# A change to a kernel

A Trainium2 kernel in raw Bass. Each change is traced through the code before it is run; then its result is given, and at the end why.

## The inputs

From the reference program:

~~~python
D_MODEL = 1024
BATCH = 1
SEQ = 512
DEPTH = 1
A_HEADS = 4
A_HEAD_DIM = 128
IDX_HEADS = 8
IDX_DIM = 64
TOPK_MAX = 256
B_HEADS = 4
B_KEY_DIM = 128
B_VAL_DIM = 128
B_CHUNK = 64
C_HEADS = 4
C_Q_RANK = 384
C_KV_RANK = 256
C_NOPE = 128
C_ROPE = 64
C_V = 128
ROPE_THETA = 10000.0
REL_BUCKETS = 32
REL_MAX_DIST = 128
D_FF = -(-8 * D_MODEL // (3 * 256)) * 256
QBLOCK = 128
EPS = 1e-6
N_BRANCH = 3
NEG_BIG = -1e30
LB_FLOOR = 1e-30
A_WIDTH = A_HEADS * A_HEAD_DIM
B_WIDTH = B_HEADS * B_VAL_DIM
C_WIDTH = C_HEADS * C_V
IN_SPLITS = (A_HEADS * A_HEAD_DIM, A_HEAD_DIM, A_HEAD_DIM,
             IDX_HEADS * IDX_DIM, IDX_DIM, IDX_HEADS,
             B_HEADS * B_KEY_DIM, B_HEADS * B_KEY_DIM,
             B_HEADS * B_VAL_DIM, B_HEADS * B_VAL_DIM,
             C_Q_RANK, C_KV_RANK, C_ROPE,
             N_BRANCH * D_MODEL)
IN_COLS = sum(IN_SPLITS)
ATTN_WIDTH = 512
N_HEADS = 8
HEAD_DIM = 64
N_KV_GROUPS = 2
HEADS_PER_GROUP = N_HEADS // N_KV_GROUPS
def setup_inputs(seed=0):
    out = dict(first_inputs(seed))
    for name, value in second_inputs(seed + 1).items():
        if name != "x":
            out[name + "_2"] = value
    return out
def setup_inputs(seed=0):
    import zlib
    import numpy as np
    out = dict(_drawn_inputs(seed))
    spreads = {}
    factors = {'mla_q_norm': 8.0,
     'mla_kv_norm': 8.0,
     'hgrn_out_norm': 8.0,
     'attn_norm': 4.16,
     'ffn_norm': 5.251,
     'final_norm': 2.828,
     'b_ada_2': 8.0,
     'norm_g_2': 8.0,
     'q_norm_g_2': 8.0,
     'k_cmp_norm_g_2': 8.0,
     'k_slc_norm_g_2': 8.0,
     'k_win_norm_g_2': 8.0,
     'cmp_pos_k_2': 8.0,
     'cmp_pos_v_2': 8.0,
     'cmp_w1_k_2': 5.345,
     'cmp_w2_k_2': 5.165,
     'ssm_a_re_2': 64.0,
     'ssm_a_im_2': 64.0,
     'ssm_log_dt_2': 64.0,
     'ssm_b_re_2': 64.0,
     'ssm_b_im_2': 64.0,
     'ssm_c_re_2': 64.0,
     'ssm_c_im_2': 64.0,
     'glu_w_2': 3.237,
     'glu_b_2': 180.244}
    for name, (base, spread) in spreads.items():
        noise = np.random.default_rng([zlib.crc32(name.encode()), seed]).standard_normal(out[name].shape)
        drawn = base * np.exp(spread * noise) if base else spread * noise
        out[name] = __import__('jax').numpy.asarray(drawn.astype(out[name].dtype))
    for name, factor in factors.items():
        out[name] = (out[name] * factor).astype(out[name].dtype)
    return out
~~~

## The kernel

This version passes the check below. Parts that the changes do not touch are left out, as marked.

~~~python
import itertools
import math
import numpy as np
from concourse import mybir
F32 = mybir.dt.float32
I32 = mybir.dt.int32
BF16 = mybir.dt.bfloat16
F32R = mybir.dt.float32r
ALU = mybir.AluOpType
ACT = mybir.ActivationFunctionType
AX = mybir.AxisListType
P = 128
# ... lines 13 to 15 left out
KD = D // P
# ... lines 17 to 19 left out
CHUNK = 2048
SLOTS = 4
PIECE = 1024
PIECES = 4
# ... lines 24 to 26 left out
NCMP = (T - 32) // 16 + 1
# ... lines 28 to 109 left out
assert sum(k for _, k in PLACES) == len(BESIDE)
# ... lines 111 to 118 left out
    return sum(k for _, k in PLACES[:i])
def width(parts):
# ... lines 121 to 126 left out
    beside = {f"rows1_{n}": [tile, tile] for n in ("bi0", "bi1")}
# ... lines 128 to 132 left out
    for i, (n, _) in enumerate(BESIDE):
# ... lines 134 to 158 left out
    at = {n: i for i, (n, _) in enumerate(plan())}
# ... lines 160 to 238 left out
SMALL = {"g_attn": 8, "g_ffn": 8, "g_final": 8, "g_cq": 3, "g_ckv": 2, "g_ob": 1, "g_2": 8, "b_ada": 24, "c2": 8,
         "glu_b": 4, "ssm_d": 16, "rel": 16, "rel_before": 16, "rel_last": 16, "g_q": 64, "g_kc": 64, "g_ks": 64, "g_kw": 64, "pos_k": 32, "w2_k": 128,
         "pos_v": 32, "w2_v": 128, "a_re": 16, "a_im": 16, "log_dt": 16}
CONST = {"ident": P, "ones": P, "misc": 4, "causal": P, "level": (LEVELS + 1) * P, "reset": T, "time": STEPS_N, "same": 32, "invf": 32,
         "cos2": P, "sin2": P, "cmp_neg": NT * CSLOT, "cmp_ok": NT * CSLOT, "least": 1}
def offsets(sizes):
    at, out = 0, {}
# ... lines 246 to 251 left out
        self.count, self.known, self.named = {}, known, {}
# ... lines 253 to 258 left out
    def at(self, name):
        return self.known[name] if self.known is not None else 1
def two_blocks_kernel(nc, wstream, ssm, xT, consts, small, pos_row, pos_col, pos_key, gated, outT, known):
    tally = Tally(known)
    up, at = tally.up, tally.at
# ... lines 264 to 270 left out
    heads = sb("heads", PIECES * PIECE)
# ... lines 272 to 274 left out
    rows = sb("rows", 24 * P)
# ... lines 276 to 281 left out
    chosen = sb("chosen", NT * (NT + 1) // 2 * P, BF16)
# ... lines 283 to 285 left out
    stat = sb("stat", 512)
# ... lines 287 to 289 left out
    ring_r, h_r, wide_r = rounded("ring", SLOTS * CHUNK), rounded("h_sb", KD * T), rounded("wide", 5760)
    heads_r, x_r = rounded("heads", PIECES * PIECE), rounded("x_sb", KD * T)
    work_r, tiles_r = rounded("work", 4608), rounded("tiles", 22 * T)
    X = x_sb[:, :].rearrange("p (k t) -> p k t", k=KD)
    H = h_sb[:, :].rearrange("p (k t) -> p k t", k=KD)
    TL = tiles[:, :].rearrange("p (k t) -> p k t", k=22)
    ROW = rows[:, 0:NT * 712].rearrange("p (n c) -> p n c", n=NT)
    coff, _ = offsets(CONST)
    soff, _ = offsets(SMALL)
# ... lines 299 to 306 left out
    score = nc.alloc_psum_tensor("score", [P, 4 * T], F32)
    sums_ = nc.alloc_psum_tensor("sum", [P, 2 * T], F32)
    U = [nc.alloc_psum_tensor(f"turn{i}", [P, T], F32) for i in range(2)]
    S = [score[:, z * T:(z + 1) * T] for z in range(2)]
    G = [sums_[:, T:2 * T], score[:, 2 * T:3 * T], score[:, 3 * T:4 * T]]
    O = [sums_[:, 0:T]]
    PAIR = [score[:, 0:2 * T], score[:, 2 * T:4 * T]]
    OUT = [sums_[:, 0:T], sums_[:, T:2 * T]]
    def part(t, a, n, **shape):
        v = t[:, a:a + n]
        return v.rearrange("p (k t) -> p k t", **shape) if shape else v
# ... lines 318 to 336 left out
    EIGHTHS = [(key, o) for key in range(NT) for o in range(8)]
    BIAS_BANKS = [[S[0], S[1]], [U[0], U[1]]]
# ... lines 339 to 354 left out
    def upto(n):
        return n * (n + 1) // 2 * P
    H_HEAD = part(wide_r, 0, KD * T, k=KD)
    H_REST = h_r[:, :].rearrange("p (k t) -> p k t", k=KD)
# ... lines 359 to 362 left out
    XG_HEAD = [part(probs_r, z * T, T) for z in range(4)] + [part(wide_r, (8 + z) * T, T) for z in range(2)]
# ... lines 364 to 382 left out
    KT2 = part(rows, 0, 4 * T, k=4)
# ... lines 384 to 389 left out
    KC2, KCB, VB = part(rows, 2688, 256, k=2), part(rows, 2944, 128, k=2), TL[:, 0, :]
# ... lines 391 to 415 left out
    WIDE_HEAD = H_REST
    WIDE_REST = [TL_REST[:, 6 + k if k < 4 else k - 2, :] for k in range(KD)]
# ... lines 418 to 432 left out
    CK = [v.rearrange("p (j a c) -> p j a c", j=16, a=STEP + 1) for v in (part(rows, 0, 2560), part(heads, 0, 2560))]
# ... lines 434 to 441 left out
    SC = {n: stat[:, 240 + 16 * i:256 + 16 * i] for i, n in enumerate(
# ... lines 443 to 447 left out
    gain_in, first_in, const_in, small_in, pos_in, x_in = sem("gain_in"), sem("first_in"), sem("const_in"), sem("small_in"), sem("pos_in"), [sem(f"x{i}_in") for i in range(4)]
    slot_in = [sem(f"slot{i}_in") for i in range(SLOTS)]
    gemm_full, gemm_done = sem("gemm_full"), sem("gemm_done")
    score_full, score_done = sem("score_full"), sem("score_done")
    turn_full, turn_done = sem("turn_full"), sem("turn_done")
    sum_full, sum_done = sem("sum_full"), sem("sum_done")
# ... lines 454 to 457 left out
    act_step, dve_step, pool_step = sem("act_step"), sem("dve_step"), sem("pool_step")
# ... lines 459 to 463 left out
    pieces, piece_of = [], {}
    for n_, parts_ in plan():
# ... lines 466 to 471 left out
    def chunk(name, t=ring):
        i = chunk_at[name]
        return t[:, (i % SLOTS) * CHUNK:(i % SLOTS) * CHUNK + chunks[i][1]]
    WOUT2 = piece_of["wout2_0"][0][0]
    def head_piece(p):
        return heads_r[:, p % PIECES * PIECE:p % PIECES * PIECE + pieces[p][2]]
# ... lines 478 to 498 left out
    with block:
        @block.sync
        def _(sp):
            sp.dma_start(sml[:, 0:KD], small[:, 0:KD]).then_inc(gain_in, 16)
            sp.dma_start(x_sb[:, 0:2 * T], xT[:, 0:2 * T]).then_inc(x_in[0], 16)
            for i, (name, cols) in enumerate(chunks):
# ... lines 505 to 515 left out
                if name == "rows2_s":
                    sp.wait_ge(gemm_full, at("full sums final 1"))
# ... lines 518 to 531 left out
                if name == "rows2_w":
                    sp.wait_ge(gemm_done, at("have u"))
# ... lines 534 to 547 left out
            for j in range(4, KD):
                sp.wait_ge(turn_done, at(f"added out {j}"))
# ... lines 550 to 552 left out
        def _(pe):
            seen, sums = set(), [0]
# ... lines 555 to 560 left out
            def gemm_bank():
                n = tally.count.get("gemm_full", 0)
                if n >= 3:
                    pe.wait_ge(gemm_done, n - 2)
# ... lines 565 to 571 left out
            def turn_bank():
                n = tally.count.get("turn_full", 0)
                if n >= 2:
# ... lines 575 to 577 left out
                    else:
                        pe.wait_ge(turn_done, n - 1 - others)
                return U[n % 2]
            def sum_bank():
                n = sums[0]
                sums[0] += 1
                if n >= 1:
                    pe.wait_ge(sum_done, n)
                return O[0]
            def product(out, pairs, ready=None):
                for i, (l, r) in enumerate(pairs):
                    if ready:
                        pe.wait_ge(ready[0], at(ready[1][i]))
                    mm = pe.matmul(out, l, r, start=(i == 0), stop=(i == len(pairs) - 1))
                return mm
            split_seen = set()
            def triple(out, name, c, n, ah, ar, start, stop, last=False, moving=False):
                p, c0, _ = [v for v in piece_of[name] if v[1] <= c][-1]
                if p not in split_seen:
                    split_seen.add(p)
                    pe.wait_ge(dve_step, at(f"split {p}"))
# ... lines 599 to 607 left out
            def split_tile(out, name, c, acts, ready=None, halves=False):
                n = len(acts)
                for k, (ah, ar) in enumerate(acts):
                    if ready:
                        pe.wait_ge(dve_step, at(ready[k]))
# ... lines 613 to 646 left out
            def run(units, n=None):
                for _ in (units if n is None else itertools.islice(units, n)):
                    pass
# ... lines 650 to 675 left out
            def square_sums(name, sums, ready, tiles_=range(NT)):
                b = gemm_bank()
                pe.wait_ge(dve_step, at(ready))
                for z, src in enumerate(sums):
                    for i, n in enumerate(tiles_):
# ... lines 681 to 683 left out
                up(gemm_full, f"full sums {name}")
            def spread(name, i=0, s=slice(0, T)):
                b = turn_bank()
# ... lines 687 to 694 stand in the diff
                        if k == KD - 1:
                            yield mm
            def turn(name, blocks, ready):
                b = turn_bank()
                pe.wait_ge(*ready)
                for src, r, dst in blocks:
# ... lines 701 to 707 stand in the diff
                    if i < last:
                        n, h = items[i]
                        cols = (n + 1) * P
                        b = score_bank()
                        pairs = [(q[:, n * P:(n + 1) * P], k[:, 0:cols]) for q, k in zip(query(h), key(h))]
                        for j, (l, r) in enumerate(pairs):
                            mm = pe.matmul(b[:, 0:cols], l, r, start=(j == 0), stop=False)
                        if masked is None:
                            mm = pe.matmul(b[:, n * P:cols], ident_b[:, :], causal_b[:, :], start=False, stop=True)
                        else:
                            mm = pe.matmul(b[:, 0:cols], ident_b[:, :], masked(n), start=False, stop=True)
                        mm.then_inc(score_full, 1)
                        up(score_full, f"full {name} score {i}")
                    if 1 <= i <= last:
                        n, h = items[i - 1]
                        b = turn_bank()
                        pe.wait_ge(score_done, at(f"{name} probs {i - 1}"))
                        for j in range(n + 1):
                            mm = pe.transpose(b[:, j * P:(j + 1) * P],
                                              probs[:, (i - 1) % 2 * T + j * P:(i - 1) % 2 * T + (j + 1) * P], ident)
                        mm.then_inc(turn_full, 1)
# ... lines 729 to 739 stand in the diff
                        up(sum_full, f"{name} summed {i - 2}")
                    if beside is not None:
                        beside(i)
                    if i >= 3 and items[i - 3][1] == heads - 1:
                        n = items[i - 3][0]
                        turn(f"{name} o {n}", [(work[:, j * P:(j + 1) * P], P, j * P) for j in range(4)],
                             (sum_done, at(f"{name} o {n}")))
            def rows_out(name, cols, acts, w, kt, used):
                for n in range(NT):
                    b = gemm_bank()
                    product(b[:, 0:cols], [(acts(k)[:, n * P:(n + 1) * P], w(k)) for k in range(kt)]).then_inc(gemm_full, 1)
# ... lines 751 to 758 stand in the diff
            pe.wait_ge(first_in, 16)
            square_sums("attn", [H[:, 0, :]], "summed attn")
            units = split_units("proj1", PROJ1, raw, first=1, last=2)
            run(units, 2)
            spread("attn")
            run(units)
            run(split_rows("rows1_av", 200, raw))
            run(split_units("proj1", PROJ1, acts1, first=2, ready=[f"split attn {k}" for k in range(KD)]))
            pe.wait_ge(const_in, 16)
            units = split_units("proj1b", PROJ1B, acts1)
            pe.wait_ge(gemm_done, at("tile ik 0"))
            pe.wait_ge(turn_done, tally.count["turn_full"])
# ... lines 771 to 782 left out
            units = itertools.chain(*[split_rows(f"rows1_bi{z}", 256, acts1) for z in range(2)], split_units("proj1g", PROJ1G, acts1),
# ... lines 784 to 790 left out
            for h in range(4):
                q, k = TL[:, 9 + h, :], TL[:, h, :]
                pe.wait_ge(gemm_done, at("tile bq 3"))
                pe.wait_ge(act_step, at("keys rec"))
                def blocks(name, pairs, ready):
                    b = turn_bank()
                    if ready is not None:
                        pe.wait_ge(dve_step, at(ready))
                    for j, (l, r) in enumerate(pairs):
                        mm = pe.matmul(b[:, j * P:(j + 1) * P], l, r, start=True, stop=True)
                    mm.then_inc(turn_full, 1)
                    up(turn_full, name)
# ... lines 803 to 814 left out
                pe.wait_ge(turn_done, at(f"rec weights {h}"))
                pe.wait_ge(gemm_done, at("have bi"))
# ... lines 817 to 826 left out
            pe.wait_ge(turn_done, at("ckvT"))
# ... lines 828 to 850 left out
            pe.wait_ge(turn_done, at("qpeT"))
            pe.wait_ge(gemm_done, at("have vc"))
# ... lines 853 to 858 left out
            for i, (key, o) in enumerate(EIGHTHS):
                if i == 0:
                    pe.wait_ge(score_done, tally.count["score_full"])
                elif i == 1:
                    pe.wait_ge(turn_done, tally.count["turn_full"])
                else:
                    pe.wait_ge(bias_done, i - 1)
                for g in range(4 * o, 4 * o + 4):
                    by = STEP_OF[g % 4]
                    pe.wait_ge(*{"act": (act_step, at(f"signs {i} {g}") if by == "act" else 0), "dve": (dve_step, at(f"steps {i}")),
# ... lines 869 to 875 left out
                        mm = pe.matmul(dst[:, :, g % 4 * 16:g % 4 * 16 + 16], l, REL[by == "act"].rearrange("p (z c) -> p z c", z=3),
                                       start=True, stop=True)
                    mm.then_inc({"act": signs_used, "dve": steps_used, "pool": pool_used}[by], 1)
# ... lines 879 to 886 stand in the diff
                b = turn_bank()
                first = branch[2 - b_]
                split_product(b[:, :], f"up_{u // 4}", u % 4 * 4 * P, [(OUT_HEAD[first + k], TL_REST[:, first + k, :]) for k in range(4)],
                              None if j else [f"split out {first + k}" for k in range(4)]).then_inc(turn_full, 1)
                up(turn_full)
                if u % 4 == 3:
                    tally.named[f"used up_{u // 4}"] = tally.count["turn_full"]
            acts = [(XG_HEAD[k], H_REST[:, k, :]) for k in range(KD)]
            mixed = [(H_HEAD[:, k, :], TL_REST[:, MIX[k], :]) for k in range(KD)]
            for j in range(8):
                b = turn_bank()
                split_product(b[:, :], f"wout_{j // 2}", j % 2 * KD * P, mixed,
                              None if j else [f"split mixed {k}" for k in range(KD)]).then_inc(turn_full, 1)
# ... lines 900 to 902 left out
            outs = [gemm_bank(), turn_bank()]
# ... lines 904 to 909 left out
            pe.wait_ge(dve_step, at("summed ffn"))
# ... lines 911 to 914 left out
            for j in range(1, NFF):
                b = gemm_bank()
                split_product(b[:, :], f"ff_{j}", 0, acts).then_inc(gemm_full, 1)
# ... lines 918 to 924 left out
                split_product(b[:, :], f"ff_{j}", KD * P, acts).then_inc(turn_full, 1)
# ... lines 926 to 928 left out
            def split_down(out, j, z):
                for k in range(11):
                    i = 11 * z + k
                    if j == 0:
                        pe.wait_ge(dve_step, at(f"split hidden {i}"))
# ... lines 934 to 955 left out
            pe.wait_ge(dve_step, at("ada summed"))
# ... lines 957 to 970 left out
            def u_half(j, hf):
                b = gemm_bank()
                w = have(f"proj2_{j // 2}").rearrange("p (c k n) -> p c k n", c=2, k=KD)
                product(b[:, HALVES[hf]], [(w[:, j % 2, k, :], H[:, k, HALVES[hf]]) for k in range(KD)],
                        None if j else (act_step, [f"normed block2 {k} {hf}" for k in range(KD)])).then_inc(gemm_full, 1)
# ... lines 976 to 979 left out
            units = itertools.chain(*[row_units(f"rows2_{n}", width(parts), H) for n, parts in ROWS2], first)
# ... lines 981 to 1022 left out
            for b4 in range(5):
                if b4 < 4:
                    for z in range(2):
                        b = turn_bank()
                        pe.wait_ge(gemm_done, at(f"in weights {z} {b4}"))
# ... lines 1028 to 1037 left out
                if b4 >= 1:
                    i = b4 - 1
                    b = O[0]
                    pe.wait_ge(*((y_done, i) if i else (sum_done, sums[0])))
# ... lines 1042 to 1052 left out
            def compress(kv):
                b = gemm_bank()
                pe.wait_ge(dve_step, at(f"blocks {kv}"))
                for i in range(2):
                    w = have(f"cmp_{kv}{i}").rearrange("p (l n) -> p l n", n=256)
                    for l in range(8):
                        mm = pe.matmul(b[0:2 * NCMP, 0:256], CB[kv][:, 8 * i + l, :], w[:, l, :], start=(i + l == 0), stop=(8 * i + l == 15))
                    mm.then_inc(gemm_full if i else cmp_used, 1)
                    up(gemm_full if i else cmp_used, f"used cmp_{kv}{i}")
                    yield
# ... lines 1063 to 1075 stand in the diff
                b = gemm_bank()
                product(b[:, :], [(w[:, k, j * P:(j + 1) * P], Y_BY_STEP[k]) for k in range(4)]).then_inc(gemm_full, 1)
                up(gemm_full)
                if j == 1:
# ... lines 1080 to 1084 left out
            compressing = compress("v")
# ... lines 1086 to 1090 left out
            def hidden_out(kv):
                b = turn_bank()
                pe.wait_ge(turn_done, at(f"hidden T {kv}"))
# ... lines 1094 to 1101 left out
            def compressed_scores():
                pe.wait_ge(turn_done, at("kcT"))
# ... lines 1104 to 1117 left out
            def compressed_sums(n):
                b = turn_bank()
                pe.wait_ge(turn_done, at(f"cmp probsT {n // 2}"))
# ... lines 1121 to 1125 left out
            def pair_scores(p):
                a_, n, hs = ROUNDS[p]
                cols = (n + 1) * P
                if p == 0:
                    pe.wait_ge(turn_done, at("qrT 3"))
                elif p == 1:
                    pe.wait_ge(gemm_done, at("hidden v"))
                elif p == CMP_AT + 1:
                    pe.wait_ge(dve_step, at("cmp masked"))
# ... lines 1135 to 1158 left out
            def pair_sums(p, q, first):
# ... lines 1160 to 1162 left out
                if h % 4 == 0:
                    if i < 8:
                        pe.wait_ge(*((y_done, 4) if i == 0 else (gemm_done, at("hidden v"))))
                    else:
                        pe.wait_ge(sum_done, at(f"pair o {i - 5}"))
                pe.wait_ge(turn_act if p in BY_ACT and first else turn_done, at(f"pair probsT {p} {first}"))
# ... lines 1169 to 1175 left out
            def wide_half(e, first):
                for k in range(4, KD) if first else range(4):
                    if first and e == 0:
                        pe.wait_ge(dve_step, at(f"split ssm {k - 4}"))
# ... lines 1180 to 1183 left out
            for p in range(len(ROUNDS) + 2):
                if p == CMP_AT:
                    compressed_scores()
                if p < len(ROUNDS):
                    pair_scores(p)
                if p >= 2:
# ... lines 1190 to 1203 stand in the diff
                    compressed_sums(CMP_SUMS.index(p))
                if p in ATT_TURNS:
                    turn_attention(ATT_TURNS.index(p))
# ... lines 1207 to 1215 left out
            for n in range(NT):
                pe.wait_ge(dve_step, at(f"split late {n}"))
# ... lines 1218 to 1220 left out
            acts = [(WIDE_HEAD[:, k, :], WIDE_REST[k]) for k in range(KD)]
            for j in range(4, 8):
                split_product(turn_bank()[:, :], f"wout2_{j // 2}", j % 2 * KD * P, acts).then_inc(turn_full, 1)
                up(turn_full)
        @block.scalar
        def _(act):
            def step(ins, name=None, sem_=act_step):
                n = up(sem_, name)
                ins.then_inc(sem_, 1)
                act.wait_ge(sem_, n)
# ... lines 1231 to 1237 left out
            def attention_exp(name, heads, logits=None, beside=None):
                for i in range(NT * heads):
# ... lines 1240 to 1242 left out
                    if i >= 2:
                        act.wait_ge(turn_full, at(f"full {name} turn {i - 2}"))
                    if h == 0 and n >= 2:
                        act.wait_ge(sum_done, at(f"{name} o {n - 2}"))
# ... lines 1247 to 1264 left out
            def head(name, dst, src):
                step(act.activation(dst, src, ACT.Identity), f"head {name}")
            def square(name, dst, src, scale=1.0):
                step(act.activation(dst, src, ACT.Square, scale=scale), f"squared {name}")
            def sums_out(name, n=NT):
                step(act.activation(SC["c"][:, 0:1], con("misc")[:, 1:2], ACT.Sqrt))
                k = drained[0]
                drained[0] += 1
                act.wait_ge(gemm_full, k + 1)
# ... lines 1274 to 1279 stand in the diff
                    act.wait_ge(x_in[k // 2], 16)
# ... lines 1281 to 1286 stand in the diff
            act.wait_ge(small_in, 16)
            dest = {"iq": 0, "ik": 4, "bf": 5, "bq": 9, "aq": 13, "ak": 17, "bg": 18}
            scales = {"bq": P ** -0.5, "aq": P ** -0.5, "bg": 0.5}
# ... lines 1290 to 1293 left out
            units = project(PROJ1)
# ... lines 1295 to 1299 left out
            for k in range(KD):
                act.wait_ge(dve_step, at(f"normed attn {k}"))
# ... lines 1302 to 1305 left out
            act.wait_ge(dve_step, at("rstd attn"))
            for n in range(NT):
                drain(ROW[:, n, 0:200], "have av" if n == NT - 1 else None, scale=ROOT[:, n:n + 1], cols=200)
# ... lines 1309 to 1312 left out
            units = project(PROJ1B)
# ... lines 1314 to 1340 left out
            def drains1():
                for z in range(2):
                    for n in range(NT):
                        drain(ROW[:, n, 200 + 256 * z:456 + 256 * z], "have bi" if (z, n) == (1, NT - 1) else None, cols=256)
# ... lines 1345 to 1376 left out
            units, ended = drains1(), [0]
            def drains(upto):
# ... lines 1379 to 1448 left out
            def signs(i):
                key, o = EIGHTHS[i]
# ... lines 1451 to 1591 left out
            units = drains2()
# ... lines 1593 to 1626 left out
            def hidden(kv):
                drain(HROW(kv)[0:2 * NCMP, :], f"hidden {kv}", func=ACT.Gelu_apprx_tanh, cols=256, rows_=2 * NCMP)
            hidden("k")
            for j in range(4):
                drain(H[:, 4 + j, :], f"glu {j}", func=ACT.Tanh, scale=0.5, bias=GLUB[:, j:j + 1])
# ... lines 1632 to 1637 left out
            def attention_head(n):
                act.wait_ge(dve_step, at(f"attn T {n}"))
                head(f"attn T {n}", WIDE_HEAD[:, 0:4, n * P:(n + 1) * P], TL[:, 6:10, n * P:(n + 1) * P])
            def second_turned(p):
                act.wait_ge(turn_full, at(f"full pair turn {p} 1"))
                if p >= 2:
                    act.wait_ge(sum_full, at(f"pair summed {ENDS[p - 2]}"))
                step(act.activation(PROBT(p, 1), U[(at(f"full pair turn {p} 1") - 1) % 2][:, 0:(ROUNDS[p][1] + 1) * P], ACT.Identity),
                     f"pair probsT {p} 1", turn_act)
            for p, (a_, n, hs) in enumerate(ROUNDS):
                act.wait_ge(dve_step, at(f"pair max {p}"))
                if p >= 2:
                    act.wait_ge(turn_full, at(f"full pair turn {p - 2} {bank_turns(p - 2)[-1][0]}"))
                for q, h in enumerate(hs):
                    i, c = item(p, q), 8 + p % 2 * 4 + q
                    if h % 4 == 0 and i >= 16:
                        act.wait_ge(sum_done, at(f"pair o {i - 13}"))
# ... lines 1655 to 1666 left out
                if p in WOUT2_HEADS:
                    if p == WOUT2_HEADS[0]:
                        act.wait_ge(turn_done, at("cmp added 3"))
# ... lines 1670 to 1676 left out
        def _(dve):
            def step(ins, name=None, sem_=dve_step):
                n = up(sem_, name)
                ins.then_inc(sem_, 1)
                dve.wait_ge(sem_, n)
            turned = [0]
            def split(name, x, head, rest):
                dve.wait_ge(act_step, at(f"head {name}"))
                tt(rest, x, head.bitcast(F32), ALU.subtract, f"split {name}")
            rested = [0]
            def weight_rests(n=1, upto=None):
                for p in range(rested[0], rested[0] + n if upto is None else upto):
                    name, c, cols = pieces[p]
                    dve.wait_ge(act_step, at(f"head {p}"))
# ... lines 1691 to 1715 left out
            def rms_scale(name, gain, heads, before=None):
                dve.wait_ge(act_step, at(f"root {name}"))
                dve.wait_ge(gemm_done, at(f"mean {name}"))
# ... lines 1719 to 1728 left out
            def add_squares(name, k, acc, x, last):
                dve.wait_ge(act_step, at(f"squared {name} {k}"))
                tt(acc, acc, x, ALU.add, last)
            def take_turn(name, dst, scalar=None, cols=T, rows_=P, view=None, eng=None):
                n = turned[0]
                turned[0] += 1
                dve.wait_ge(turn_full, n + 1)
                src = U[n % 2][0:rows_, 0:cols]
                if view is not None:
                    src = view(src)
                if scalar is None:
                    ins = dve.tensor_copy(dst, src)
                else:
                    ins = dve.tensor_scalar(dst, src, scalar, None, ALU.mult)
                step(ins, name, turn_done)
            def attention_max(name, heads, finish, take_o=None, biased=None, beside=None):
                items = [(n, h) for n in range(NT) for h in range(heads)]
                last = len(items)
                for i in range(last + 3):
# ... lines 1748 to 1761 left out
                    if 1 <= i <= last:
                        n, h = items[i - 1]
                        if i - 1 >= 2:
                            dve.wait_ge(sum_full, at(f"{name} summed {i - 3}"))
# ... lines 1766 to 1780 left out
            def sum_out(fill, write):
                dve.wait_ge(sum_full, at(fill))
                write(O[0])
            def probs_over_sums(name, dst, heads):
                def finish(n):
                    last = (n + 1) * heads - 1
                    dve.wait_ge(score_done, at(f"{name} probs {last}"))
                    r = stat[:, 16 + (n % 2) * 8:16 + (n % 2) * 8 + heads]
# ... lines 1789 to 1795 stand in the diff
                    step(dve.tensor_tensor(dst(n).rearrange("p (h d) -> p h d", h=heads), o3, rb, ALU.mult),
                         f"{name} o {n}", sum_done)
                return finish
            def o_to_tiles(name, first):
                def take(n):
# ... lines 1801 to 1815 stand in the diff
            rms_scale("attn", lambda k: sm("g_attn")[:, k:k + 1], X_HEAD, before=lambda: weight_rests(2))
            weight_rests(2)
            dve.wait_ge(gemm_done, at("have av"))
            tt(ROW[:, :, 128:136], ROW[:, :, 128:136], ROOT.unsqueeze(2).broadcast_to([P, NT, 8]), ALU.mult)
# ... lines 1820 to 1848 left out
            for i in range(TOPK // 8):
# ... lines 1850 to 1852 left out
                if i == 4:
                    dve.wait_ge(act_step, at("rec ln"))
# ... lines 1855 to 1858 left out
            dve.wait_ge(act_step, at("rec floor"))
# ... lines 1860 to 1867 left out
            dve.wait_ge(gemm_done, at("tile bq 3"))
            dve.wait_ge(act_step, at("keys rec"))
# ... lines 1870 to 1875 left out
            def rec_cross(h):
                dve.wait_ge(act_step, at(f"rec ends {h}"))
# ... lines 1878 to 1883 left out
            def rec_mean(h):
                r = stat[:, 32 + h:48:4]
                dve.wait_ge(act_step, at(f"squared rec {h}"))
# ... lines 1887 to 1895 left out
            for h in range(4):
# ... lines 1897 to 1920 left out
                for l in range(LEVELS):
# ... lines 1922 to 1924 left out
                    dve.wait_ge(act_step, at(f"rec e {h} {l}"))
# ... lines 1926 to 1933 left out
                    if h == 1 and l < 4:
                        dve.wait_ge(gemm_done, at(f"tanh bg {l}"))
# ... lines 1936 to 1938 left out
                    if (h, l) == (2, 5):
                        dve.wait_ge(act_step, at("squared latents"))
# ... lines 1941 to 1976 left out
            dve.wait_ge(act_step, at("trig"))
# ... lines 1978 to 2028 left out
            def steps(i):
                key, o = EIGHTHS[i]
# ... lines 2031 to 2036 left out
            for i, (key, o) in enumerate(EIGHTHS):
# ... lines 2038 to 2041 left out
                for n in range(key, NT, 2):
                    lo, count = upto(n) + key * P + 16 * o, min(2, NT - n)
                    parts_ = BIAS_BANKS[i % 2][(n - key) // 2].rearrange("p (e c) -> p e c", e=2)[:, 0:count, 0:192]
                    parts_ = parts_.rearrange("p e (z t h) -> p e h t z", z=3, h=4)
# ... lines 2046 to 2060 left out
            attention_max("dsa", 4, probs_over_sums("dsa", lambda n: work[:, 0:T], 4), o_to_tiles("dsa", 13), biased, beside=beside_dsa)
# ... lines 2062 to 2203 left out
            def fold_out_weights():
                t1, t2, c0, c1 = cols32("t1"), cols32("t2"), CK[0][:, :, 0, :], CK[1][:, :, 0, :]
# ... lines 2206 to 2225 left out
            def squares_final(k):
                if k == 1:
                    dve.wait_ge(act_step, at("squared block2 0"))
# ... lines 2229 to 2242 left out
            def last_summed(hf):
                s = HALVES[hf]
                for z, name in enumerate(("final", "block2")):
                    dve.wait_ge(act_step, at(f"squared {name} 7 {hf}"))
                    tt(SQ[z][:, s], SQ[z][:, s], SQ[4 + z][:, s], ALU.add, f"summed final 7 {hf}" if z else None)
            def half_rstd(hf):
                s = slice(2 * hf, 2 * hf + 2)
                mean, mean2, root, root2 = MEANS[:, 0, s], MEANS[:, 1, s], ROOT[:, s], ROOT2[:, s]
                dve.wait_ge(act_step, at(f"root final {hf}"))
                dve.wait_ge(gemm_done, at(f"mean final {hf}"))
# ... lines 2253 to 2257 left out
                dve.wait_ge(act_step, at(f"root block2 {hf}"))
# ... lines 2259 to 2310 left out
            for b in range(4):
                s_, c_, t1, wr, wi = SSM("sin", b), SSM("cos", b), SSM("t1"), SSM("wr"), SSM("wi")
                sr, si = SSM("sr", b), SSM("si", b)
                dve.wait_ge(act_step, at(f"waves {b}"))
# ... lines 2315 to 2338 left out
            dve.wait_ge(gemm_done, at("have rows2"))
# ... lines 2340 to 2366 left out
            def blocks(kv, tile):
                pos = sm(f"pos_{kv}")
                dve.wait_ge(swapped[kv], 32)
                for e, g, hf in itertools.product(range(2), range(2), range(2)):
                    r = slice(64 * e, 64 * e + 64)
                    src = (TL[r, tile, :] if e == g else SWAPPED[kv][r, :]).rearrange("p (n l) -> p l n", l=16)
                    tt(CB[kv][r, 8 * hf:8 * hf + 8, g * NCMP:(g + 1) * NCMP], src[:, e:16:2, hf:hf + NCMP],
                       pos[r, 16 * hf + e:16 * hf + 16:2].unsqueeze(2).broadcast_to([64, 8, NCMP]), ALU.add,
                       f"blocks {kv}" if e and g and hf else None)
            dve.wait_ge(gemm_done, at("have vcr 0"))
# ... lines 2377 to 2391 stand in the diff
                step(dve.tensor_copy(GB[z], R2[:, :, 1024 + z:1048:3]), "branch logits" if z == 2 else None)
            take_turn("hidden T k", HIDK[:, :, 0:2 * NCMP], cols=P, view=lambda v: v.rearrange("p (k t) -> p k t", k=2)[:, :, 0:2 * NCMP])
            for j in range(4):
                if j % 2 == 0:
# ... lines 2396 to 2401 stand in the diff
                stt(TL[:, 2 + j, :].rearrange("p (m a) -> p a m", a=STEP), H[:, 4 + j, :].rearrange("p (a m) -> p a m", a=STEP), 1.0,
                    TL[:, 10 + j, :].rearrange("p (a m) -> p a m", a=STEP), ALU.add, ALU.mult, "ssm out" if j == 3 else None)
                if j == 2:
# ... lines 2405 to 2410 stand in the diff
            cn = con("cmp_neg").rearrange("p (n t) -> p n t", n=NT)
            ck = con("cmp_ok").rearrange("p (n t) -> p n t", n=NT)
            s4 = CMP_P.rearrange("p (n h t) -> p n h t", n=NT, h=8)
            s3 = CMP_P.rearrange("p (k t) -> p k t", t=CSLOT)
            m32, r32 = stat[:, 256:288], stat[:, 288:320]
            def compressed(p):
# ... lines 2417 to 2432 left out
                if p == 2:
# ... lines 2434 to 2436 left out
                    for z in range(4):
                        r = slice(32 * z, 32 * z + 32)
                        step(dve.tensor_copy(VB[r, :].rearrange("p (g d) -> p g d", g=2)[:, :, 64 * z:64 * z + 64],
                                             U[m % 2][r, 0:P].rearrange("p (g d) -> p g d", g=2)),
                             None, turn_done if z == 3 else dve_step)
                    dve.wait_ge(pool_step, at("rstd kc"))
                    tt(kr, kr, stat[0:NCMP, 32:34].unsqueeze(2).broadcast_to([NCMP, 2, 64]), ALU.mult)
# ... lines 2444 to 2457 stand in the diff
                    m = CMP_TURNS.index(p)
                    take_turn(f"cmp probsT {m}", CMP_T[:, m * T:(m + 1) * T])
                if p in CMP_SUMS:
                    m, n = turned[0], CMP_SUMS.index(p)
                    turned[0] += 1
                    dve.wait_ge(turn_full, m + 1)
                    step(dve.tensor_tensor(ATT[:, n, :], U[m % 2][:, :], ATT[:, n, :], ALU.add), f"cmp added {n}", turn_done)
            def pair_finish(i):
# ... lines 2466 to 2471 left out
                dve.wait_ge(sum_full, at(f"pair summed {i}"))
# ... lines 2473 to 2479 left out
            def attention_rest(n):
                cols = slice(n * P, (n + 1) * P)
                dve.wait_ge(act_step, at(f"head attn T {n}"))
                tt(tiles_r[:, 6 * T:10 * T].rearrange("p (k t) -> p k t", k=4)[:, :, cols], TL[:, 6:10, cols],
                   WIDE_HEAD[:, 0:4, cols].bitcast(F32), ALU.subtract, f"split late {n}")
            def take_attention(n):
# ... lines 2486 to 2488 left out
                dve.wait_ge(gemm_done, at("have za"))
# ... lines 2490 to 2493 left out
            for p in range(len(ROUNDS) + 2):
                if p == CMP_AT:
                    dve.wait_ge(score_full, at("full cmp"))
                    tt(s4, PAIR[p % 2].rearrange("p (n h t) -> p n h t", n=NT, h=8),
                       cn.unsqueeze(2).broadcast_to([P, NT, 8, CSLOT]), ALU.add, "cmp masked")
                if p < len(ROUNDS):
                    cols, heads_ = (ROUNDS[p][1] + 1) * P, len(ROUNDS[p][2])
                    dve.wait_ge(score_full, at(f"full pair {p}"))
                    if p >= 2:
                        dve.wait_ge(score_done, at(f"pair probs {ENDS[p - 2]}"))
                    c = 8 + p % 2 * 4
# ... lines 2505 to 2510 stand in the diff
                    for bank in bank_turns(p - 1):
                        k_, c = len(bank) * (ROUNDS[p - 1][1] + 1) * P, at_head(p - 1, bank[0])
                        if p - 1 in BY_ACT and bank[0]:
                            turned[0] += 1
                            continue
                        take_turn(f"pair probsT {p - 1} {bank[0]}", part((probs, probsT)[(p - 1) % 2], c, k_), cols=k_)
# ... lines 2517 to 2542 left out
        def _(pool):
            def step(ins, name=None):
                n = up(pool_step, name)
                ins.then_inc(pool_step, 1)
                pool.wait_ge(pool_step, n)
            pool.wait_ge(const_in, 16)
            half = con("misc")[:, 0:1]
            for name, v in (("rec 0", stat[:, 32:48:4]), ("rec 1", stat[:, 33:48:4]), ("latents", stat[:, 48:56]), ("rec 2", stat[:, 34:48:4]),
# ... lines 2551 to 2553 left out
                if name == "q":
                    pool.wait_ge(dve_step, at("key steps"))
# ... lines 2556 to 2570 left out
            pool.wait_ge(act_step, at("cmp exp"))
# ... lines 2572 to 2604 left out
~~~

## The check

Each version is built for the chip and then run in the instruction-level simulator with its race detector on. The run must end, and the outputs must be finite and agree with the reference within bounds. A version can fail by a data race, a semaphore race, a deadlock, NaN or inf, wrong values, a read of memory that it has not written, or a refusal by the build. The simulator fills memory that was never written with NaN and refuses most reads of bytes that still belong to an earlier tile.

## Change 1, to the kernel above

~~~diff
--- before.py
+++ after.py
@@ -687,8 +687,22 @@
                 pe.wait_ge(dve_step, at(f"diagonal {name}"))
                 pe.matmul(b[:, s], ones, DIAG[i][:, s], start=True, stop=True).then_inc(turn_full, 1)
                 up(turn_full)
-            def split_pair(outs, names, acts, ready):
-                for k, (ah, ar) in enumerate(acts):
+            def split_pair(outs, names, acts, ready, heads_first=0):
+                parts_ = [[v for v in piece_of[name] if v[1] <= c][-1] for name, c in names]
+                for b, (p, c0, _), (name, c) in zip(outs, parts_, names) if heads_first else ():
+                    pe.wait_ge(act_step, at(f"head {p}"))
+                    for k, (ah, ar) in enumerate(acts[:heads_first]):
+                        w = head_piece(p)[:, c - c0 + k * P:c - c0 + (k + 1) * P]
+                        pe.wait_ge(act_step, at(f"head raw {k}"))
+                        pe.matmul(b[:, :], w, ah, start=(k == 0), stop=False)
+                        pe.wait_ge(dve_step, at(ready[k]))
+                        pe.matmul(b[:, :], w, ar, start=False, stop=False)
+                for b, (p, c0, _), (name, c) in zip(outs, parts_, names) if heads_first else ():
+                    split_seen.add(p)
+                    pe.wait_ge(dve_step, at(f"split {p}"))
+                    for k, (ah, ar) in enumerate(acts[:heads_first]):
+                        pe.matmul(b[:, :], chunk(name, ring_r)[:, c + k * P:c + (k + 1) * P], ah, start=False, stop=False)
+                for k, (ah, ar) in list(enumerate(acts))[heads_first:]:
                     pe.wait_ge(dve_step, at(ready[k]))
                     for b, (name, c) in zip(outs, names):
                         mm = triple(b[:, :], name, c + k * P, P, ah, ar, k == 0, k == KD - 1, k == KD - 1)
@@ -701,7 +715,8 @@
                     mm = pe.transpose(b[0:src.shape[1], dst:dst + r], src, ident[0:r, 0:r])
                 mm.then_inc(turn_full, 1)
                 up(turn_full, f"full turn {name}")
-            def attention(name, heads, query, key, value, width, masked=None, beside=None):
+            def attention(name, heads, query, key, value, width, masked=None, beside=None, other=None):
+                made_by = sums[0]
                 items = [(n, h) for n in range(NT) for h in range(heads)]
                 last = len(items)
                 for i in range(last + 3):
@@ -729,11 +744,18 @@
                         up(turn_full, f"full {name} turn {i - 1}")
                     if 2 <= i <= last + 1:
                         n, h = items[i - 2]
-                        if h == 0:
+                        if h == 0 and other is None:
                             b = sum_bank()
+                        elif h == 0:
+                            sums[0] += 1
+                            if n == 1:
+                                pe.wait_ge(gemm_done, other - 2)
+                            else:
+                                pe.wait_ge(sum_done, made_by + max(n - 1, 0))
+                            b = G[other % 3] if n % 2 else O[0]
                         pe.wait_ge(turn_done, at(f"{name} probsT {i - 2}"))
                         for j in range(n + 1):
-                            mm = pe.matmul(O[0][:, h * width:(h + 1) * width],
+                            mm = pe.matmul(b[:, h * width:(h + 1) * width],
                                            probsT[:, (i - 2) % 2 * T + j * P:(i - 2) % 2 * T + (j + 1) * P],
                                            value(h, j), start=(j == 0), stop=(j == n))
                         mm.then_inc(sum_full, 1)
@@ -751,8 +773,11 @@
                     up(gemm_full)
             raw = [(RAW_HEAD[:, k, :], RAW_REST[:, k, :]) for k in range(KD)]
             acts1 = [(X_HEAD[:, k, :], H_REST[:, k, :]) for k in range(KD)]
+            pe.wait_ge(x_in[0], 16)
+            for _ in range(3):
+                pe.matmul(U[1][:, 0:256], X[:, 0, 0:P], X[:, 1, 0:256], start=True, stop=True)
             outs = [G[0], G[1]]
-            for mm in split_pair(outs, [("proj1_0", 0), ("proj1_0", KD * P)], raw, [f"split raw {k}" for k in range(KD)]):
+            for mm in split_pair(outs, [("proj1_0", 0), ("proj1_0", KD * P)], raw, [f"split raw {k}" for k in range(KD)], 2):
                 mm.then_inc(gemm_full, 1)
                 up(gemm_full)
             tally.named["used proj1_0"] = tally.count["gemm_full"]
@@ -879,8 +904,9 @@
                 run(units, BESIDE_BIAS[i])
             pe.wait_ge(bias_done, len(EIGHTHS))
             pe.wait_ge(dve_step, at("chosen 3"))
+            tally.named["other sums dsa"] = tally.count["gemm_full"] + 1
             attention("dsa", 4, lambda h: [TL[:, 13 + h, :]], lambda h: [TL[:, 17, :]],
-                      lambda h, j: ROW[:, j, 0:128], P, masked=lambda n: chosen[:, upto(n):upto(n + 1)],
+                      lambda h, j: ROW[:, j, 0:128], P, masked=lambda n: chosen[:, upto(n):upto(n + 1)], other=tally.count["gemm_full"] + 1,
                       beside=lambda i: i in DSA_AT and beside(f"dsa {DSA_AT.index(i)}"))
             branch = (5, 9, 13)
             for u, (j, b_) in enumerate(GATES):
@@ -1063,13 +1089,14 @@
             def hidden_turn(kv):
                 turn(f"hidden {kv}", [(HROW(kv)[0:2 * NCMP, k * P:(k + 1) * P], 2 * NCMP, 64 * k) for k in range(2)],
                      (gemm_done, at(f"hidden {kv}")))
-            run(units, 2)
+            run(units, 3)
+            assert next(units, "ended") == "ended"
+            compressing = compress("k")
             for i in range(4):
                 turn(f"k2 {i}", [(K2(i)[:, n, :], P, n * P) for n in range(NT)], (dve_step, at("k roped")))
-                if i % 2:
-                    run(units, 1)
-            assert next(units, "ended") == "ended"
-            run(compress("k"))
+                if i == 1:
+                    run(compressing, 1)
+            run(compressing)
             w = have("glu").rearrange("p (k n) -> p k n", k=4)
             pe.wait_ge(y_in, 16 * 16)
             for j in range(4):
@@ -1190,14 +1217,14 @@
                     for heads_ in bank_turns(p - 2):
                         for q in heads_:
                             pair_sums(p - 2, q, heads_[0])
+                if p == 3:
+                    turn("kc", [(KC2[0:NCMP, g, :], NCMP, 32 * g) for g in range(2)], (dve_step, at("kc normed")))
                 if 1 <= p <= len(ROUNDS):
                     pair_turns(p - 1)
                 if p == 0:
                     hidden_turn("v")
                 if p in (1, 2):
                     hidden_out("kv"[p - 1])
-                if p == 3:
-                    turn("kc", [(KC2[0:NCMP, g, :], NCMP, 32 * g) for g in range(2)], (dve_step, at("kc normed")))
                 if p in CMP_TURNS:
                     compressed_turn(CMP_TURNS.index(p))
                 if p in CMP_SUMS:
@@ -1274,6 +1301,8 @@
                 step(act.activation(ROOT, G[k % 3][:, 0:NT], ACT.Sqrt, bias=con("misc")[:, 1:2], scale=1.0 / D), f"root {name}")
                 step(act.activation(MEAN[:, 0:n], G[k % 3][:, 0:n], ACT.Identity, bias=con("misc")[:, 1:2], scale=1.0 / D),
                      f"mean {name}", gemm_done)
+            act.wait_ge(dve_step, at("begun"))
+            step(act.activation(SC["c"][:, 0:1], stat[:, 60:61], ACT.Square))
             act.wait_ge(gain_in, 16)
             for k in range(KD):
                 if k % 2 == 0:
@@ -1281,6 +1310,7 @@
                 step(act.activation(RAW_HEAD[:, k, :], X[:, k, :], ACT.Identity, scale=sm("g_attn")[:, k:k + 1]), f"head raw {k}")
                 if k == 1:
                     weight_heads(2)
+            for k in range(KD):
                 square(f"attn {k}", H[:, k, :], X[:, k, :])
             weight_heads(2)
             act.wait_ge(first_in, 16)
@@ -1789,7 +1819,8 @@
                     step(dve.reciprocal(r, r))
                     dve.wait_ge(sum_full, at(f"{name} summed {last}"))
                     w = T // heads
-                    o3 = O[0][:, :].rearrange("p (h d) -> p h d", h=heads)
+                    from_ = G[at(f"other sums {name}") % 3] if name == "dsa" and n % 2 else O[0]
+                    o3 = from_[:, :].rearrange("p (h d) -> p h d", h=heads)
                     rb = r.unsqueeze(2).broadcast_to([P, heads, w])
                     if n:
                         dve.wait_ge(turn_full, at(f"full turn {name} o {n - 1}"))
@@ -1801,15 +1832,16 @@
                     take_turn(f"{name} oT {n}", TL[:, first:first + 4, n * P:(n + 1) * P],
                               view=lambda v: v.rearrange("p (j t) -> p j t", j=4))
                 return take
+            step(dve.memset(stat[:, 60:61], 0.0), "begun")
             dve.wait_ge(gain_in, 16)
             for k in range(KD):
                 dve.wait_ge(act_step, at(f"head raw {k}"))
                 stt(RAW_REST[:, k, :], X[:, k, :], sm("g_attn")[:, k:k + 1], RAW_HEAD[:, k, :].bitcast(F32), ALU.mult, ALU.subtract, f"split raw {k}")
                 if k == 1:
                     weight_rests(2)
-                    dve.wait_ge(act_step, at("squared attn 0"))
-                if k:
-                    add_squares("attn", k, H[:, 0, :], H[:, k, :], "summed attn" if k == KD - 1 else None)
+            dve.wait_ge(act_step, at("squared attn 0"))
+            for k in range(1, KD):
+                add_squares("attn", k, H[:, 0, :], H[:, k, :], "summed attn" if k == KD - 1 else None)
             weight_rests(2)
             dve.wait_ge(first_in, 16)
             dve.wait_ge(small_in, 16)
@@ -2377,15 +2409,13 @@
             blocks("k", 0)
             for i in range(2):
                 take_turn(None, KT2[:, i, :])
-            blocks("v", 1)
-            for i in range(2, 4):
-                take_turn(None, KT2[:, i, :])
-            for cleared in (VB, part(rows, 2176, 512), part(rows, 2944, 128)):
-                step(dve.memset(cleared, 0.0), "cleared" if cleared is VB else None)
             for n in range(NT):
                 qv, qd = [v[:, n, 0:512].rearrange("p (h t) -> p h t", h=8) for v in (R2, QR)]
                 cb, sb_ = [v[:, n:n + 1, :].broadcast_to([P, 8, 32]) for v in (cos2, sin2)]
                 rope(qv[:, :, 0:32], qv[:, :, 32:64], cb, sb_, ta, tb, qd[:, :, 0:32], qd[:, :, 32:64], name="q roped" if n == NT - 1 else None)
+                if n == 0:
+                    for i in range(2, 4):
+                        take_turn(None, KT2[:, i, :])
             dve.wait_ge(gemm_done, at("have zs"))
             dve.wait_ge(y_in, 16 * 16)
             for z in range(3):
@@ -2396,6 +2426,7 @@
                     for i in (j, j + 1):
                         take_turn(f"qrT {i}", TL[:, 18 + i, :])
                 if j == 0:
+                    blocks("v", 1)
                     zs4 = tiles[:, 10 * T:14 * T]
                     stt(zs4, zs4, 0.5, tiles[:, 14 * T:18 * T], ALU.mult, ALU.mult)
                 dve.wait_ge(gemm_done, at(f"glu {j}"))
@@ -2405,6 +2436,8 @@
                     dve.wait_ge(act_step, at("branch gates"))
                     for z in range(3):
                         ts(GB[z], GB[z], 0.5, 0.5, ALU.mult, ALU.add)
+            for cleared in (VB, part(rows, 2176, 512), part(rows, 2944, 128)):
+                step(dve.memset(cleared, 0.0))
             for j in range(4):
                 take_turn(f"qT {j}", TL[:, 14 + j, :])
             kr = KCRAW[0:NCMP, :].rearrange("p (g t) -> p g t", g=2)
@@ -2444,14 +2477,6 @@
                     for d in range(2):
                         tt(KC2[0:NCMP, :, 64 * d:64 * d + 64], kr,
                            sm("g_kc")[0:NCMP, :].unsqueeze(1).broadcast_to([NCMP, 2, 64]), ALU.mult, "kc normed" if d else None)
-                if p == 3:
-                    m = turned[0]
-                    turned[0] += 1
-                    dve.wait_ge(turn_full, m + 1)
-                    for e in range(2):
-                        r = slice(64 * e, 64 * e + 64)
-                        step(dve.tensor_copy(KCB[r, :, 32 * e:32 * e + NCMP], U[m % 2][r, 0:64].rearrange("p (g t) -> p g t", g=2)[:, :, 0:NCMP]),
-                             "kcT" if e else None, turn_done if e else dve_step)
                 if p == CMP_AT + 1:
                     step(dve.tensor_reduce(m32, s3, AX.X, ALU.max), "cmp max")
                 if p in CMP_TURNS:
@@ -2505,6 +2530,14 @@
                     step(dve.tensor_reduce(stat[:, c:c + heads_].rearrange("p (s e) -> p e s", e=2),
                                            PAIR_OF(p).rearrange("p (e s t) -> p e s t", e=2, s=heads_ // 2)[:, :, :, 0:cols], AX.X, ALU.max, negate=True),
                          f"pair max {p}")
+                if p == 3:
+                    m = turned[0]
+                    turned[0] += 1
+                    dve.wait_ge(turn_full, m + 1)
+                    for e in range(2):
+                        r = slice(64 * e, 64 * e + 64)
+                        step(dve.tensor_copy(KCB[r, :, 32 * e:32 * e + NCMP], U[m % 2][r, 0:64].rearrange("p (g t) -> p g t", g=2)[:, :, 0:NCMP]),
+                             "kcT" if e else None, turn_done if e else dve_step)
                 if 1 <= p <= len(ROUNDS):
                     if p >= 3:
                         dve.wait_ge(sum_full, at(f"pair summed {ENDS[p - 3]}"))
~~~

### Trace

1. Diff, in order.
 - `split_pair` gains `heads_first`: banks G[0], G[1]; waits on "head p", "head raw k", `ready[k]`, "split p".
 - `attention` gains `other`: odd n goes to G[other % 3], even n to O[0].
 - Three unsignalled PE matmuls write U[1][:, 0:256].
 - dsa names "other sums dsa".
 - `run(units, 3)` comes before the k2 turns; compress "k" is split around k2 2 and 3.
 - The kc turn moves before `pair_turns(2)`.
 - ScalarE gets a Square of stat[:, 60:61] behind "begun"; the X squares get their own loop.
 - The DVE finish reads G on odd n.
 - DVE: memset of stat 60; square adds after the raw splits; `blocks("v", 1)`, k2 takes 2 and 3 and three memsets move; name "cleared" goes; the kcT copy moves.

2. `split_pair`, first trips. Columns 0 and 1024 with PIECE = 1024 give pieces 0 and 1, head slots 0 and 1. For piece 0, k=0: wait "head 0", "head raw 0", head×head with start=True, wait "split raw 0", head×rest. k=1 has start=False. Piece 1 does the same in its own bank. The second loop waits "split 0" and "split 1", then adds weight rest × activation head for k=0, 1. The tail runs k=2..7 with start false and stop at k=7. Each k gets its three products once. G[0] and G[1] lie at sums_ T:2T and score 2T:3T, different banks, so neither start clears the other's bits.

3. Could these waits form a cycle? ScalarE runs raw 0, raw 1, heads 0 and 1, raws 2..7, squares 0..7. DVE runs "begun", raw split 0, raw split 1, weight rests 0 and 1, raw splits 2..7, then the adds. ScalarE needs only "begun" from DVE, which is DVE's first step. PE follows both. No cycle.

4. Squares: `add_squares` waits "squared attn k" for k=1..7, and the explicit wait covers 0. The accumulator H[:, 0, :] is first changed after square 0 has landed. "summed attn" stays on k=7.

5. Warm-up matmuls: x_in[0] at 16 covers x_sb[:, 0:2T], which is k=0 and k=1, so both operands are loaded. U[1]'s next TensorE use is later on the same queue, and the Trainium skill's TensorE page says matmuls complete in program order. Later in-place writes to X wait on the mean and root, downstream of later matmuls. The new stat column is written by DVE and waited for by ScalarE.

6. dsa sums. With N the gemm_full count, other = N+1. Index N+1 shares its bank with index N-2, whose drain makes gemm_done N-1 = other-2. n=0 waits sum_done made_by; n=1 waits gemm_done; n=2 waits made_by+1, after o 0; n=3 waits made_by+2, after o 1. `sums[0]` rises four times, matching four sum_done. DVE picks the same bank by `at("other sums dsa") % 3`, set to the same N+1. In the loop's last trip, turn "dsa o 3" waits for the last read, so a later gemm_bank is safe.

7. Could `beside(...)` inside dsa take that G bank? One bank at index N leaves G[(N+1)%3] free; a second gemm allocation before dsa ends would meet it with only a gemm_done wait. The body of `beside` is left out. The +1 fits one reserved neighbour bank. Nothing printed shows a second, so this stays the residual risk.

8. Units: formerly up to 2+1+1 trips, then "ended". `islice` stops early, so three remaining units fit both versions, four would trip the assertion. The generator's length is left out. gemm order is units, then compress k, as before, so ScalarE drains keep their indices.

9. compress "k": its first trip needs "blocks k", which DVE makes before taking k2 0. Then PE issues k2 2 and 3, which DVE takes after rope n=0. In between no other gemm_bank is taken, so the held bank stays exclusive. The turn order k2 0..3 matches the takes.

10. `blocks("v", 1)` now runs in the glu loop at j=0, after qrT 0 and 1. It reads TL 1 and SWAPPED. Printed writes in between: KT2 (rows 0:2048), QR, the branch logits, HIDK, TL 18 and 19; then zs4 on TL 10..13 comes after it. None named hits TL 1; the addresses of QR, HIDK and SWAPPED are left out. PE's compress v waits "blocks v" and starts after the glu loop, while the glu matmuls do not need it, so no cycle shows.

11. Memsets now follow "hidden T k". Do they wipe HIDK? Cleared are TL 0, rows 2176:2688 and 2944:3072. KT2 ends at 2048 and KC2 is 2688:2944, so 2048:2176 leaves exactly 128 columns, enough for HIDK's 2×64. The 512 cleared columns match a v operand of 2×2×4×32 whose padding the memset fills (the v copy reads all 32 rows per block while NCMP = 31). That placement is inferred, but the sizes fit closely. VB and KCB are filled later, at p=2 and p=3, so both stay initialised. No printed wait names "cleared".

12. kc turn. PE at p=3: sums for pair 1, kc, pair turns 2. DVE at p=3: pair max 3, kcT copy, probsT 2. The orders agree, and `turned` counts kc exactly where PE issues it. "kc normed" is produced in DVE's p=2 step, before PE's p=3 needs it. ScalarE takes its banks by `at(...)`, so parity follows the shift. The copy's last step increments turn_done once.

13. Weighing: start-up, turn order and sum counts close on printed lines. The riskiest new access is the odd dsa sum in G[other % 3], closed by `pe.wait_ge(gemm_done, other - 2)` and the final turn wait, subject to the unseen `beside`. The moved memsets come next. No certain fault appears; the forecast is a pass.

Verdict before the run: it passes the check (chance of passing: 77 in 100).

### Result

The version failed with a data race.

~~~text
PsumBankConflict: PSUM bank conflict (core 0): DVE READ(turn1) and the earlier PE WRITE(turn1) both use PSUM bank 7, partitions 0-31, and nothing orders them: the earlier instruction is PE instruction #1661 and engine DVE is only synchronized with PE instructions through #1660.
Prior Instruction I-2336 :  PE Matmult wait:S[turn_done]>=55 out=[dt.float32@turn1_set+128:[[512, 128], [1, 128]]] in=[dt.float32@wide_set+2688:[[5760, 128], [1, 128]], dt.float32@probsT_set+512:[[1024, 128], [1, 128]]] start_tensor_calc=True stop_tensor_calc=True tile_size=(128, 128) tile_position=(0, 0)  update:S[sum_full]++1
Current Instruction I-11283 : DVE TensorCopy wait:S[turn_full]>=56 out=[dt.float32@probsT_set:[[1024, 128], [1, 128]]] in=[dt.float32@turn1_set:[[512, 128], [1, 128]]]  update:S[turn_done]++1
~~~

## Trying a fix

The message sets PE #1661, which writes turn1 from column 128 and increments sum_full, against a DVE TensorCopy of turn1 columns 0 to 127. A sum product thus lands in a turn bank. The change replaced `O[0]` by `b` in that product, but binds `b` to a sum bank only at h == 0. Every trip rebinds `b` earlier, by `b = score_bank()` and `b = turn_bank()`. At i = 3 the turn of item 2 takes `b`; then item 1, with h = 1 and width 128, writes `b` from column 128, while DVE copies item 2 after turn_full 56. The operand in wide, not ROW, shows an attention other than dsa; dsa has the same slip. The repair needs a name for the sum bank that survives the trips of h = 1 to 3 for both attentions.

~~~diff
--- before.py
+++ after.py
@@ -746,5 +746,5 @@
                         n, h = items[i - 2]
                         if h == 0 and other is None:
-                            b = sum_bank()
+                            sum_to = sum_bank()
                         elif h == 0:
                             sums[0] += 1
@@ -753,8 +753,8 @@
                             else:
                                 pe.wait_ge(sum_done, made_by + max(n - 1, 0))
-                            b = G[other % 3] if n % 2 else O[0]
+                            sum_to = G[other % 3] if n % 2 else O[0]
                         pe.wait_ge(turn_done, at(f"{name} probsT {i - 2}"))
                         for j in range(n + 1):
-                            mm = pe.matmul(b[:, h * width:(h + 1) * width],
+                            mm = pe.matmul(sum_to[:, h * width:(h + 1) * width],
                                            probsT[:, (i - 2) % 2 * T + j * P:(i - 2) % 2 * T + (j + 1) * P],
                                            value(h, j), start=(j == 0), stop=(j == n))
~~~

The first item summed has h == 0, so `sum_to` is always bound, and it keeps its bank for all heads of one n. With `other` None that is `O[0]`, as before the change; in dsa it is the bank that the DVE finish reads. No count or wait moves. The remaining risk is a fault that this one hid: a left-out `beside` unit that takes the same G bank during dsa, or the moved memsets. A pass is likelier than not. Chance of passing: 86 in 100.

The patched version passed the check.

The run confirms that separating the sum bank's name from `b` removes the conflict; it does not test the bank choice for dsa alone, and the patched version was not run on a chip. The patch cures the fault, adds no wait and gives up no part of the change. "Every trip rebinds `b` earlier" is false: the code has `if i < last:` and `if 1 <= i <= last:`, so trip last + 1 rebinds nothing. "Both attentions" guesses at left-out calls.

## Why change 1 failed

Before the change the product named `O[0]` itself, so no rebinding of `b` could move heads 1 to 3. The deciding rule is that a Python name holds its latest binding, whatever it was meant for at h == 0.

The PSUM page of the Trainium skill says that two engines on one bank × quadrant at once raise `PSUM_COLLISION`, whatever the columns. A chip is harmed: an overlap can give wrong reads, and even without one heads 1 to 3 never reach the bank that `o3` reads.

The trace in hindsight. Step 6 went wrong. It checked waits and counts and then said "DVE picks the same bank", assuming `b` still held the h == 0 choice at every head. It never quoted the changed matmul output, and step 1 listed only "odd n goes to G[other % 3], even n to O[0]", omitting that `O[0]` became `b` for every call, `other=None` included.

The printed kernel, though not the diff's hunks, shows the two earlier bindings of `b`. The trace followed only the trips with h == 0; one trip with h = 1 worked by hand would have shown the slip.

Step 7 asked about `beside` taking the G bank; the patched version leaves that allocation unchanged and passes, so no fault appeared there. Step 13 called the sum counts closed, but counts do not show the destination; its "No certain fault appears" and its forecast of a pass were wrong.

To carry over. When a fixed output such as `O[0]` is replaced by a local that is bound only on some trips, follow every rebinding of that name through a trip that skips the binding, here h = 1, and for every caller of the shared helper.
